# A change to a kernel

A Trainium2 kernel in raw Bass. Each change is traced through the code before it is run; then its result is given, and at the end why.

## The inputs

From the reference program:

~~~python
D_MODEL = 1024
BATCH = 1
SEQ = 512
DEPTH = 2
HEAD_DIM = 64
EPS = 1e-6
LRU_WIDTH = D_MODEL // 2
LRU_BLOCKS = 8
LRU_BLOCK = LRU_WIDTH // LRU_BLOCKS
LRU_CONV = 4
LRU_C = 8.0
SB_HEADS = 8
SB_WIDTH = SB_HEADS * HEAD_DIM
Q_BLOCK = 128
N_EVEN_SPLITS = 5
SWA_HEADS = D_MODEL // HEAD_DIM
SWA_KV_HEADS = 4
SWA_GROUP = SWA_HEADS // SWA_KV_HEADS
WINDOW = 128
D_FF = 2816
FFN_CONV = 3
N_EVEN = (DEPTH + 1) // 2
N_ODD = DEPTH // 2
N_A_LAYERS = DEPTH // 2
N_B_LAYERS = DEPTH - N_A_LAYERS
DIFF_HEADS = D_MODEL // (2 * HEAD_DIM)
DIL_GROUPS = ((128, 1), (512, 4), (2048, 16))
N_GROUPS = len(DIL_GROUPS)
DIL_HEADS = D_MODEL // HEAD_DIM
D_FF_2 = 4 * D_MODEL
ROPE_THETA = 10000.0
BLOCK = 128
LAM_STD = 0.1
_drawn_inputs = setup_inputs
def setup_inputs(seed=0):
    out = dict(first_inputs(seed))
    for name, value in second_inputs(seed + 1).items():
        if name != "x":
            out[name + "_2"] = value
    return out
def setup_inputs(seed=0):
    import zlib
    import numpy as np
    out = dict(_drawn_inputs(seed))
    spreads = {}
    factors = {'norm_mix_g': 6.274,
     'norm_ffn_g': 5.214,
     'ev_ba': 8.0,
     'ev_bx': 8.0,
     'ev_qn_g': 8.0,
     'ev_kn_g': 8.0,
     'od_qn_g': 8.0,
     'od_kn_g': 8.0,
     'od_sinks': 4.042,
     'ffn_conv_b': 6.882,
     'a_norm_2': 2.862,
     'a_q_gain_2': 5.462,
     'a_k_gain_2': 5.428,
     'a_lam_q1_2': 5.415,
     'a_lam_k1_2': 4.597,
     'a_sub_gain_2': 4.603,
     'kv_norm_2': 8.0,
     'kv_k_gain_2': 8.0,
     'b_norm_2': 8.0,
     'b_q_gain_2': 8.0,
     'm_norm_2': 2.729,
     'a_lam_q2_2': 3.791,
     'a_lam_k2_2': 2.979}
    for name, (base, spread) in spreads.items():
        noise = np.random.default_rng([zlib.crc32(name.encode()), seed]).standard_normal(out[name].shape)
        drawn = base * np.exp(spread * noise) if base else spread * noise
        out[name] = __import__('jax').numpy.asarray(drawn.astype(out[name].dtype))
    for name, factor in factors.items():
        out[name] = (out[name] * factor).astype(out[name].dtype)
    return out
~~~

## The kernel

This version passes the check below. Parts that the changes do not touch are left out, as marked.

~~~python
from contextlib import ExitStack
import math
import numpy as np
import concourse.bass as bass
from concourse import mybir
F32 = mybir.dt.float32
F32R = mybir.dt.float32r
BF16 = mybir.dt.bfloat16
ALU = mybir.AluOpType
ACT = mybir.ActivationFunctionType
AX = mybir.AxisListType
P = 128
S = 512
D = 1024
DC = D // P
DH = 64
NB = S // P
# ... lines 18 to 46 left out
        np.eye(P, dtype=np.float32),
# ... lines 48 to 70 left out
    def __init__(self, kind, n, kc, weights, rhs, gain=0, dest=0, rope=False, perm=0, gate=None, source="", layer=0, first=0):
        self.kind, self.n, self.kc, self.weights, self.rhs = kind, n, kc, weights, rhs
# ... lines 73 to 75 left out
        self.products = None
        self.early = self.joint = False
        self.ada = (0, 0, 1)
# ... lines 79 to 82 left out
        self.normed = 0
        self.fold = None
        self.raw_next = None
        self.norm = None
        self.next = None
# ... lines 88 to 95 left out
def program(nc, a, out):
# ... lines 97 to 104 left out
    with ctx:
# ... lines 106 to 108 left out
        MOD = sb("mods", [P, 96])
# ... lines 110 to 123 left out
        raw = [sb(f"w_raw{j}", [P, DC * P]) for j in range(2)]
# ... lines 125 to 177 left out
        PS = ctx.enter_context(nc.psum_tensor("banks", [P, 8 * S], F32))
        bank = [PS[:, j * S:(j + 1) * S] for j in range(8)]
        G = bank[0:2]
        def zt(k, n=1):
            return Z[:, k * S:(k + n) * S] if isinstance(k, int) else Z[:, bass.ds(k * S, n * S)]
        def zrows(rows, k):
            return Z[rows, k * S:(k + 1) * S] if isinstance(k, int) else Z[rows, bass.ds(k * S, S)]
# ... lines 185 to 217 left out
        def dil_low(p, part):
            return past(7 * p + LOW_PARTS.index(part) + 1)
        def ch(t, k, w=S):
            return t[:, k * w:(k + 1) * w] if isinstance(k, int) else t[:, bass.ds(k * w, w)]
        w_raw = [sem("w_raw0"), sem("w_raw1")]
        s_whi, s_wlo, w_scaled = sem("w_hi_ready"), sem("w_lo_ready"), sem("w_scaled")
        gemm = sem("gemm_done")
# ... lines 225 to 234 left out
        n_sq, n_add, n_ss, n_ln, n_rstd, n_t, n_hi, n_lod, n_lop = (
            sem("n_" + n) for n in ("sq", "add", "ss", "ln", "rstd", "t", "hi", "lo_dve", "lo_pool"))
        tile_done, h_sq, h_ss, h_ln, h_rstd, h_cos, h_sin, h_sum, h_out, h_tp, h_take, h_tab, h_v = (
            sem("h_" + n) for n in ("tile_done", "squares", "sums", "log", "rstd", "by_cos", "by_sin", "rope_sum", "normed", "transposed", "taken", "tables", "values_copied"))
# ... lines 239 to 246 left out
        def cols_of(w, k0, kc, first, per):
            def view(i):
                n0 = first + per * i
                c = w[k0:k0 + kc * P, n0:n0 + P] if isinstance(n0, int) else w[k0:k0 + kc * P, bass.ds(n0, P)]
                return c.rearrange("(c p) n -> p c n", p=P)
            return view
        steps = []
        JOINT = False
        def gemm_stage(kind, n, kc, w, rhs, k0=0, first=0, gain=0, dest=0, rope=False, perm=0, gate=None, source=""):
            st = Stage(kind, n, kc, [cols_of(w, k0, kc, first, 2 * P), cols_of(w, k0, kc, first + P, 2 * P)], rhs,
                       gain=gain, dest=dest, rope=rope, perm=perm, gate=gate, source=source)
            steps.append(("gemm", st))
        panels, gain_panels = [], []
        def panel(w, first, dest, normed=0, gain=None, scale=1.0, rope=False, perm=0, fold=None):
# ... lines 261 to 263 left out
            st.normed, st.gain, st.scale, st.index, st.fold = normed, gain, scale, len(panels), fold
            st.norm = current_norm[0]
            st.group = panels[-1].group if panels and steps[-1][1] is panels[-1] else st
            panels.append(st)
            if normed:
                st.gain_index = len(gain_panels)
                gain_panels.append(st)
                Stage.seen["normed tiles"] = st.tiles + NB
            steps.append(("gemm", st))
        norms, sums = [0], [0]
        current_norm, norm_list = [None], []
        class Norm:
            def __init__(self, index, raw, fresh, shift, gain, sum_index):
                self.index, self.raw, self.fresh, self.shift, self.gain, self.sum_index = index, raw, fresh, shift, gain, sum_index
                self.before = DC * sum(not n.raw for n in norm_list)
                self.for_panel = False
                norm_list.append(self)
        def raw_step(gain, fresh=True):
            if fresh:
                sums[0] += 1
            current_norm[0] = Norm(norms[0], True, fresh, None, gain, sums[0])
            if fresh:
                last = [st for kind, st in steps if kind == "gemm"][-1]
                last.squares, last.raw_next = sums[0] - 1, current_norm[0]
            steps.append(("norm", (norms[0], sums[0], None, None, fresh)))
            norms[0] += 1
        def norm_step(scale, shift, fresh=True):
            current_norm[0] = Norm(norms[0], False, fresh, shift, None, sums[0] + 1)
            if fresh:
                sums[0] += 1
                if steps:
                    [st for kind, st in steps if kind == "gemm"][-1].squares = sums[0] - 1
            steps.append(("bar", None))
            steps.append(("norm", (norms[0], sums[0], scale, shift, fresh)))
            norms[0] += 1
        def ffn(layer):
# ... lines 300 to 302 left out
            for c0, n in PARTS:
                st = Stage("ffn", 2 * n, DC, [cols_of(wg, 0, DC, c0 * P, P), cols_of(wu, 0, DC, c0 * P, P)],
                           "h", layer=layer, first=c0)
                steps.append(("gemm", st))
                gemm_stage("down", DC, n, wd, "mid", k0=c0 * P, gate=layer * 48 + 40, source="f")
        def mlp(layer):
            raw_step(lambda c: col("m_norm", c + layer * DC))
            for part in range(FF2 // D):
                gemm_stage("relu", DC, DC, a["m_w_up_2"][layer], "h", first=part * D)
                steps[-1][1].norm = current_norm[0]
                gemm_stage("down", DC, DC, a["m_w_down_2"][layer], "mid", k0=part * D, gate=None, source="r")
# ... lines 314 to 317 left out
        steps.append(("lru", None))
        panel(ev, 2 * LW, 24, S, a["ev_qn_g"], Q_SCALE)
        panel(ev, 3 * LW, 28, S, a["ev_kn_g"])
        panel(ev, 4 * LW, 32)
        steps += [("stick", None), ("mods", 0), ("bar", None)]
# ... lines 323 to 334 stand in the diff
        od = a["od_w_in"][0]
# ... lines 336 to 342 stand in the diff
        qkv = a["a_w_qkv_2"][0]
        for half in range(2):
            panel(qkv, half * S, 4 * half, S, a["a_q_gain_2"], Q_SCALE, rope=True)
# ... lines 346 to 349 left out
        steps.append(("diff", None))
# ... lines 351 to 353 left out
        for half in range(2):
            raw_step(None, fresh=half == 0)
# ... lines 356 to 361 left out
            steps.append(("dil", 4 * half))
# ... lines 363 to 365 left out
        steps.append(("bar", None))
        for (kind, args), (_, st) in zip(steps, steps[1:]):
            if kind == "norm":
                st.early = not norm_list[args[0]].raw
                st.joint = JOINT and st.early and st.kind != "panel"
                assert not st.early or st.base % 2 == 0
        for n, (kind, base) in enumerate(steps):
            if kind == "dil":
                st = next(st for k, st in steps[n:] if k == "gemm")
                st.early, st.after_dil = True, base
            if kind == "diff":
                st = next(st for k, st in steps[n:] if k == "gemm")
                st.early = st.after_diff = True
        stages = [st for k, st in steps if k == "gemm"]
        for s0, s1 in zip(stages, stages[1:] + [None]):
            s0.next_kc, s0.next = s1.kc if s1 else None, s1
# ... lines 382 to 386 left out
        df = {e: sem(f"diff_{e}") for e in ("high_parts", "low_parts", "scores", "neg_max", "probs", "inverted", "ratio", "eps_scaled", "combined", "turned", "taken", "values_added", "squares", "mean_square", "log_mean", "rms_scale", "normed", "output_high", "output_low")}
        stk = {e: sem(f"stick_{e}") for e in ("high_parts", "low_parts", "values_in", "scores", "abs", "exp", "log", "softplus", "suffix_sums", "weights", "values_added", "output_high", "output_low")}
        lam_rows = [tmp[4][:, k * 256:(k + 1) * 256] for k in range(2)]
        def par_rows():
            src = {"a_sub_gain": a["a_sub_gain_2"], "ev_conv_w": a["ev_conv_w"][0].rearrange("j n -> (j n)"),
                   "ffn_conv_w": a["ffn_conv_w"].rearrange("l j n -> (l j n)")}
            for name in PT.at:
                v = src.get(name)
                if v is None:
# ... lines 396 to 405 left out
            for k, (q, kk) in enumerate((("a_lam_q1_2", "a_lam_k1_2"), ("a_lam_q2_2", "a_lam_k2_2"))):
# ... lines 407 to 409 left out
        par_loads = sorted(par_rows(), key=lambda load: load[0])
        n_par = [sum(load[0] == t for load in par_loads) for t in range(PT_TILES + 1)]
        def par_bank(t):
# ... lines 413 to 426 stand in the diff
        def ada_load(sp, part, i):
            q = ada_parts[part]
            if q["before"] + i >= 4:
                sp.wait_ge(s_acc, past(q["before"] + i - 3))
            assert (q["before"] + i) % 4 == i % 4
# ... lines 432 to 438 stand in the diff
            if k:
                dve.wait_ge(s_acc, past(q["before"] + i))
                dve.scalar_tensor_tensor(t, w, cc, t, ALU.mult, ALU.add).then_inc(s_acc, 1)
            else:
                dve.tensor_scalar(t, w, cc, None, ALU.mult).then_inc(s_acc, 1)
        def ada_of(st, l):
            first, n, units = st.ada
            return range(first + n * min(l, units) // units, first + n * min(l + 1, units) // units)
        dv2, s_kzero = sem("dve_start"), sem("k_zero_rows")
# ... lines 448 to 450 left out
        token_norms = [n for n in norm_list if n.raw and any(k == "gemm" and st.kind == "panel" and st.norm is n for k, st in steps)]
        def lows_of(ni):
            if norm_list[ni].raw and not norm_list[ni].fresh:
                return [], DIL_LOWS
            return ([], list(range(DC))) if norm_list[ni].raw or norm_list[ni].shift else (list(range(0, DC, 2)), list(range(1, DC, 2)))
        def low_done(ni, c):
            eng = 0 if c in lows_of(ni)[0] else 1
            before = sum(len(lows_of(n)[eng]) for n in range(ni))
            return (n_lop, n_lod)[eng], before + lows_of(ni)[eng].index(c) + 1
# ... lines 460 to 473 left out
        def tile_ready(eng, st, b):
            if b < NB - 1:
                eng.wait_ge(tile_done, past((NB - 1) * st.index + b + 1))
            else:
                eng.wait_ge(gemm, past(st.base + NB))
# ... lines 479 to 483 left out
        def wide_norms_to(norm):
            return sum(n.fresh and n not in token_norms and n.index <= norm.index for n in norm_list)
        def token_norms_to(norm):
            return sum(n.fresh and n.index <= norm.index for n in token_norms)
        def first_of(norm):
            return [st for st in panels if st.norm is norm][0]
# ... lines 490 to 520 left out
        HEADS = 16
# ... lines 522 to 561 left out
        def _(sp):
# ... lines 563 to 572 left out
            for i in range(4, FIRST * DC):
                first_weights(i)
            sp.dma_start(raw[0][:, :].rearrange("p (c n) -> p c n", n=P), stages[0].weights[0](0)).then_inc(w_raw[0], 16)
            sp.dma_start(Z[:, 0:N_MASK * P], a["masks"]).then_inc(s_masks, 16)
            sp.wait_ge(s_zgate, 1)
            for w, name in enumerate(("ev_wa", "ev_wx")):
# ... lines 579 to 582 left out
            def load(st, i, j):
# ... lines 584 to 586 left out
                sp.dma_start(raw[j][:, 0:st.kc * P].rearrange("p (c n) -> p c n", n=S if st.kind == "panel" else P), st.weights[j](i)).then_inc(w_raw[j], 16)
            for st in stages:
                lo = 0
                if st.normed:
# ... lines 591 to 624 left out
        def _(pool):
            starts(pool, [s_wlo, n_lop, wn["k_other"], df["high_parts"]])
            def diff():
                e = df
                q_hi, _, k_hi, _ = parts("diff")
                last = next(st for st in panels if st.ends == "diff")
                pool.wait_ge(gemm, past(last.base + last.n))
                zero([qk[64:128, 5 * S:6 * S], qk[64:128, 7 * S:8 * S], qk[0:64, 9 * S:10 * S], qk[0:64, 11 * S:12 * S]])
                for h in range(1, 8):
# ... lines 634 to 638 left out
                    for c, (r, t) in enumerate(zip(HALF, k_hi)):
# ... lines 640 to 642 left out
            def window():
                e = wn
                _, _, k_hi, k_lo = parts("window")
                for j in range(4):
                    own, other = j % 2, 1 - j % 2
                    pool.wait_ge(e["scores"], past(4 * j - 4))
                    for n, (done, t) in enumerate((("k_high", k_hi), ("k_low", k_lo))):
# ... lines 650 to 655 left out
            def split(st, i, j):
# ... lines 657 to 659 left out
                pool.tensor_tensor(wlo[j][:, 0:n], raw[j][:, 0:n], whi[j][:, 0:n], ALU.subtract).then_inc(s_wlo, 1)
            def zero_rows(n_bars, kind):
# ... lines 662 to 664 left out
                if kind == "window":
                    todo = [qk[HALF[1 - par], (4 + 4 * par) * S:(8 + 4 * par) * S].rearrange("p (t n) -> p t n", n=2 * S)[:, :, 0:S] for par in range(2)]
                zero(todo)
            def dil(base):
                last = next(st for st in panels if st.first_pair == base)
                by_quarter = [qk[HALF[1 - par], :].rearrange("p (t h l) -> p t h l", h=2, l=P)[:, :, par, :] for par in range(2)]
                pool.wait_ge(gemm, past(last.base + last.n))
# ... lines 672 to 680 left out
            for at_step, (kind, st) in enumerate(steps):
                if kind == "bar":
                    n_bars += 1
                if kind in ("window",):
                    zero_rows(n_bars, kind)
                if kind == "stick":
                    pool.wait_ge(gemm, past(stick_values.base + stick_values.n))
# ... lines 688 to 692 left out
                if kind == "window":
                    window()
                if kind == "norm":
                    ni, _, _, shift, _ = st
                    if ni:
                        split(next(s for k, s in steps[at_step:] if k == "gemm"), 0, 0)
                    for c in lows_of(ni)[0]:
                        norm_low(pool, n_lop, ni, c, shift)
                if kind != "gemm":
                    continue
                split_before = steps[at_step - 1][0] == "norm"
# ... lines 704 to 712 left out
        def run_units(eng, st, do, unroll=False):
# ... lines 714 to 725 left out
            elif n == 4:
# ... lines 727 to 730 left out
        def _(pe):
            starts(pe, [dl[e] for e in ("block_scores", "max_turned", "scores", "values_added")] + [wn[e] for e in ("scores", "turned", "values_added")] + [df[e] for e in ("scores", "turned", "values_added", "mean_square")] + [stk[e] for e in ("scores", "suffix_sums", "values_added")]
                   + [tile_done, h_tp, n_ss, gemm])
# ... lines 734 to 739 left out
            def keep_rate(n):
                for _ in range(n):
                    pe.matmul(bank[3], identb[:, :], maskb[:, 0:S], start=True, stop=True)
            def bar(waits=0):
# ... lines 744 to 746 left out
                keep_rate(waits)
# ... lines 748 to 754 left out
            def turn(st, b):
# ... lines 756 to 758 left out
                for j in range(st.normed // P):
                    mm = pe.transpose(turned(n)[:, j * P:(j + 1) * P], tmp[4 + n % 2][:, j * P:(j + 1) * P], ident)
                mm.then_inc(h_tp, 1)
            def panel(st):
                before = pending[0]
                for l in range(NB):
                    par, u = l % 2, st.base + l
                    pe.wait_ge(s_whi, past(u + 1))
                    for b in range(NB):
                        if l == 0:
                            if st.after_dil is not None and b == NB - 1:
# ... lines 770 to 774 left out
                        for c in range(2):
                            k = 2 * l + c
                            rows = slice(k * S + b * P, k * S + (b + 1) * P)
                            if st.perm and not st.normed:
# ... lines 779 to 791 left out
                        if b == NB - 1:
                            mm.then_inc(gemm, 1)
                        elif l == NB - 1:
# ... lines 795 to 800 stand in the diff
                                pe.wait_ge(h_take, past(st.tiles))
                            if f == 6:
                                dil_turn(st.first_pair)
# ... lines 804 to 811 stand in the diff
                g = f // 2 + 1 if f < 4 else 0
                pe.wait_ge(dl["reduced"], past(8 * p + f - (1 if first else 3)))
                if f == 2:
# ... lines 815 to 833 left out
            def dil_turn(p):
                pe.wait_ge(dl["rows_spread"], past(2 * p + 2))
                if p % NB == 0:
                    pe.wait_ge(dl["reduced"], past(8 * p + 5))
# ... lines 838 to 849 stand in the diff
                hi, lo = {"h": (hhi, hlo), "y": (yhi, ylo), "mid": (mhi, mlo)}[st.rhs]
                def first_two():
                    u = st.base
# ... lines 853 to 856 left out
                    for k in range(st.kc):
                        ready(st, True, "hi", k)
                        for par in range(2):
                            for w in (whi, wlo):
                                pe.matmul(G[par], w[par][:, k * P:(k + 1) * P], hi[:, k * S:(k + 1) * S], start=k == 0 and w is whi, stop=False)
                    for k in range(st.kc):
                        ready(st, True, "lo", k)
                        for par in range(2):
                            mm = pe.matmul(G[par], whi[par][:, k * P:(k + 1) * P], lo[:, k * S:(k + 1) * S], start=False, stop=k == st.kc - 1)
                            if k == st.kc - 1:
                                mm.then_inc(gemm, 1)
                def after_attention(st, g, par, u, e, high, low_before, low):
                    out_low = e["output_low"] if e is df else e["output"]
# ... lines 870 to 880 left out
                    mm.then_inc(gemm, 1)
                def do(this, before):
# ... lines 883 to 888 left out
                    first = isinstance(l, int) and l == 0
                    pe.wait_ge(evac[par], past(half))
                    pe.wait_ge(s_whi, past(u + 1))
                    if first and st.after_dil is not None:
# ... lines 893 to 913 left out
                    mm.then_inc(gemm, 1)
                    if st.products:
                        n = len(st.products[1])
                        products(*st.products, first=n * (u - st.base), n=n)
                    if first and st.kind == "relu" and norm_fresh[0]:
                        norm_fresh[0] = False
                        pe.wait_ge(n_add, past((DC + 1) * st.norm.sum_index))
                        pe.matmul(bank[2], ones, sq_sum, start=True, stop=True).then_inc(n_ss, 1)
                run_units(pe, st, do, unroll=st.products is not None or st.joint)
            def ready(st, first, part, k):
                if not first:
                    return
                high = part == "hi"
# ... lines 927 to 929 left out
                elif st.rhs == "h":
                    done, c = low_done(ni, k)
                    pe.wait_ge(done, past(c))
                elif st.source == "f":
                    pe.wait_ge(f_hi if high else f_lo, past(mid_base["f"] + k + 1))
                elif st.source == "r":
# ... lines 936 to 938 left out
            def norm(ni, si, scale, shift, fresh):
                norm_seen[0] = ni + 1
                norm_fresh[0] = fresh and norm_list[ni].raw
# ... lines 942 to 948 stand in the diff
            pe.wait_ge(s_x, 16)
            def first_square(c):
                pe.wait_ge(n_sq, past(c + 1))
                mm = pe.matmul(bank[2], ones, squares[c % 2], start=c == 0, stop=c == DC - 1)
                mm.then_inc(n_add if c < DC - 1 else n_ss, 1)
# ... lines 954 to 967 left out
            def add_up(sums, block):
                for t in range(DC):
                    c = block * DC + t
                    mm = pe.matmul(sum_column(c), sums[:, t * P:(t + 1) * P], ones[:, 0:1], start=True, stop=True)
                mm.then_inc(s_red, 1)
            def products(part, blocks, first=0, n=None):
                q = ada_parts[part]
                for i in range(first, first + (n or DC * len(blocks))):
                    b, t = blocks[i // DC], i % DC
                    if t == 0 or i == first:
                        pe.wait_ge(s_acc, past(q["before"] + DC * (b + 1)))
                    c = q["blocks"][b] * DC + t
                    mm = pe.matmul(sum_column(c), q["sums"][b][:, t * P:(t + 1) * P], ones[:, 0:1], start=True, stop=True)
                    if t == DC - 1:
                        mm.then_inc(s_red, 1)
            for b in range(FIRST):
# ... lines 984 to 997 left out
            def stick():
                e = stk
                pe.wait_ge(h_take, past(stick_values.tiles))
                def scores(i, par, chunks):
# ... lines 1002 to 1008 left out
                    for kt in chunks:
                        if kt == NB - 1:
                            pe.wait_ge(e["output_low"], past(h - 1))
                        if kt == 2 and par and i:
                            products(0, [i - 1])
# ... lines 1014 to 1052 left out
            def window():
                e = wn
                q_hi, q_lo, k_hi, k_lo = parts("window")
                zero_rows_in(2)
                def scores(h):
                    pair, par, j = h // 2, h % 2, h // 4
                    if par == 0:
                        pe.wait_ge(e["q_low"], past(pair + 1))
                        pe.wait_ge(e["k_low"], past(j + 1))
                        pe.wait_ge(e["k_other"], past(2 * j + 2))
                    if h == 4:
                        zero_rows_in(2)
                    pe.wait_ge(e["probs"], past(h - 2))
                    for b in range(NB):
                        z = window_scores(h, b)
                        qh, ql = (t[pair % 2][:, b * P:(b + 1) * P] for t in (q_hi, q_lo))
                        kh, kl = (t[par][j % 2][:, max(b - 1, 0) * P:(b + 1) * P] for t in (k_hi, k_lo))
                        pe.matmul(z, qh, kh, start=True, stop=False)
                        pe.matmul(z, qh, kl, start=False, stop=False)
# ... lines 1072 to 1074 left out
                def turn(h, half):
                    pe.wait_ge(e["scaled"], past(h + 1))
                    pe.wait_ge(e["taken"], past(2 * h + half))
                    for n, (kb, b) in enumerate(TURNS[4 * half:4 * half + 4]):
# ... lines 1079 to 1092 left out
                for s in range(HEADS + 3):
                    if 2 <= s < HEADS + 2:
                        turn(s - 2, 0)
                    if s + 2 < HEADS:
                        scores(s + 2)
                    if 2 <= s < HEADS + 2:
# ... lines 1099 to 1104 stand in the diff
                    g, par, regions = dil_quad(q)
                    t, n = ST[q % 2], regions[-1][0] + regions[-1][1]
                    qh, ql, kh, kl = dil_q_high(g, p), dil_q_low(g), dil_k_high(g, p), dil_k_low(g, p)
# ... lines 1108 to 1145 left out
                last = next(st for st in panels if st.first_pair == base)
# ... lines 1147 to 1165 left out
            def diff():
                e = df
                last = next(st for st in panels if st.ends == "diff")
# ... lines 1169 to 1197 left out
                def values(h):
                    pe.wait_ge(e["taken"], past(NB * h + NB))
                    pe.wait_ge(e["normed"], past(h))
# ... lines 1201 to 1226 left out
            for at_step, (kind, st) in enumerate(steps):
                if kind == "bar":
                    after = steps[at_step + 1] if at_step + 1 < len(steps) else (None, None)
                    bar(8 if after[0] == "norm" and not norm_list[after[1][0]].raw and at_step else 0)
                elif kind == "norm":
                    norm(*st)
                elif kind == "gemm" and st.kind == "panel":
                    panel(st)
                elif kind == "gemm":
# ... lines 1236 to 1238 left out
                elif kind == "lru":
                    lru()
                elif kind == "mods":
                    continue
                elif kind == "stick":
                    stick()
                elif kind == "diff":
                    diff()
                elif kind == "window":
                    window()
# ... lines 1249 to 1260 left out
        def _(act):
# ... lines 1262 to 1271 left out
            def bar():
# ... lines 1273 to 1285 left out
            def inverse_rms(si):
                wide = sum(n.fresh and n not in token_norms and n.sum_index <= si for n in norm_list)
                act.wait_ge(n_ss, past(si))
# ... lines 1289 to 1314 left out
            def scale_rows(st, l):
# ... lines 1316 to 1319 left out
                for c in range(2):
                    rows = raw[par][:, c * S:(c + 1) * S]
# ... lines 1322 to 1325 left out
            def high(kc, par, u, half, st=None, l=0):
# ... lines 1327 to 1330 left out
                act.wait_ge(gemm, past(u - 1))
                act.activation(whi[par][:, 0:kc * P], raw[par][:, 0:kc * P], ACT.Copy).then_inc(s_whi, 1)
            def square(st, b):
                n, w = st.tiles + b, st.normed
# ... lines 1335 to 1340 left out
            def head_scale(st, b):
                n, H = st.tiles + b, st.normed // DH
# ... lines 1343 to 1345 left out
                if st.norm.raw:
# ... lines 1347 to 1352 left out
            def take(st, b):
                n, J = st.tiles + b, st.normed // P
# ... lines 1355 to 1364 left out
            def copy_values(st, b):
# ... lines 1366 to 1369 left out
                if st.norm.raw:
# ... lines 1371 to 1382 left out
            def following(st, l):
                return (st, l) if l < NB else (st.next, l - NB)
            def token_stats(norm):
                k = token_norms_to(norm)
                act.wait_ge(n_ss, past(norm.sum_index))
                act.activation(token_sums, bank[7][:, 0:2 * NB], ACT.Copy).then_inc(t_copied, 1)
                act.wait_ge(t_copied, past(k))
                act.activation(token_rstd, token_sums, ACT.Ln, bias=eps, scale=1.0 / D).then_inc(t_log, 1)
                act.wait_ge(t_log, past(k))
                act.activation(token_rstd, token_rstd, ACT.Exp, scale=-0.5).then_inc(t_rstd, 1)
            def panel(st):
                if pending[0]:
                    pending[0]()
                    pending[0] = None
                for l in range(NB):
# ... lines 1398 to 1404 stand in the diff
                    if panel_before[0]:
                        panel_rest(panel_before[0], l)
                    if l < 2 or st.next.kind == "panel":
# ... lines 1408 to 1414 left out
                    if st is stick_values and l == 1:
                        stick_q()
                    if st is stick_values and l == 3:
# ... lines 1418 to 1421 left out
                if st.normed:
# ... lines 1423 to 1428 left out
                panel_before[0] = st if st.normed else None
            def post(st, l, par, u, half):
                t = half - st.base // 2
                k = st.kbase + l
                def gelu():
                    act.wait_ge(gemm, past(u + 1))
                    act.activation(zt(4 + l), G[par], ACT.Gelu_apprx_tanh).then_inc(evac[par], 1)
                def ffn():
# ... lines 1437 to 1447 left out
                def down():
# ... lines 1449 to 1455 left out
                    if st.squares is not None:
# ... lines 1457 to 1459 left out
                return {"gelu": gelu, "ffn": ffn, "relu": relu, "down": down}.get(st.kind, lambda: None)
            def gemm_units(st):
                def do(this, before):
                    l, par, u, half = this
                    last = isinstance(l, int) and l == st.n - 1
                    kc = st.next_kc if last else st.kc
                    if kc and not (st.early and isinstance(l, int) and l == 0):
                        high(kc, 1 - par, u + 1, half + par, st.next if last else None)
                    follow = post(st, *before) if before else pending[0]
                    if follow:
                        follow()
                    if st.kind == "relu" and not before and norm_fresh[0]:
# ... lines 1472 to 1477 left out
            def norm(nxt, ni, si, scale, shift, fresh):
                norm_fresh[0] = fresh
                if norm_list[ni].raw:
# ... lines 1481 to 1483 left out
                if fresh and si > 1:
                    inverse_rms(si)
                for c in range(DC):
                    act.wait_ge(n_t, past(norm_list[ni].before + c + 1))
# ... lines 1488 to 1516 left out
            def stick_k():
                act.wait_ge(h_take, past(stick_values.tiles))
                for r, t in zip(HALF, stick_parts(0)[2]):
                    ins = act.activation(t[r, :], zrows(r, 28), ACT.Copy)
                ins.then_inc(stk["high_parts"], 1)
            def stick():
                e = stk
                def high_parts(i):
# ... lines 1525 to 1527 left out
                    for r, t in zip(HALF, k_hi):
# ... lines 1529 to 1568 left out
            def window():
# ... lines 1570 to 1613 left out
            def dil(base):
# ... lines 1615 to 1651 left out
                act.wait_ge(gemm, past(last.base + last.n))
# ... lines 1653 to 1715 left out
            def diff():
# ... lines 1717 to 1736 left out
                def scale(h):
# ... lines 1738 to 1741 left out
                    act.wait_ge(e["normed"], past(h))
                    act.activation(zt(30), zt(29), ACT.Exp, scale=-0.5).then_inc(e["rms_scale"], 1)
                def y_high(h):
                    act.wait_ge(e["normed"], past(h + 1))
                    act.activation(ch(yhi, h), ytile[:, :], ACT.Copy).then_inc(e["output_high"], 1)
                following = next(st for st in panels if st.ends == "diff").next
# ... lines 1748 to 1765 left out
            for at_step, (kind, st) in enumerate(steps):
                if kind == "bar":
                    bar()
                elif kind == "norm":
                    norm(steps[at_step + 1][1], *st)
                elif kind == "gemm" and st.kind == "panel":
                    panel(st)
                elif kind == "gemm":
                    gemm_units(st)
                    other_tables[0] = other_tables[0] or st.kind == "ffn"
                elif kind == "mods":
                    continue
                elif kind == "lru":
                    lru()
                elif kind == "stick":
                    stick()
                elif kind == "diff":
                    diff()
                elif kind == "window":
                    window()
# ... lines 1786 to 1788 left out
        def _(dve):
            starts(dve, [dl[e] for e in ("low", "reduced", "rows_spread", "diagonal", "class_diagonal", "output")]
                   + [wn[e] for e in ("k_low", "q_low", "reduced", "neg_max", "summed", "inverted", "scaled", "output_low")]
                   + [df[e] for e in ("low_parts", "neg_max", "inverted", "ratio", "eps_scaled", "combined", "normed", "output_low")]
# ... lines 1793 to 1795 left out
            def bar():
# ... lines 1797 to 1808 left out
            def add_square(si, c, par):
                dve.wait_ge(n_sq, past(DC * si + c + 1))
                dve.wait_ge(n_add, past((DC + 1) * si + 1 + c))
# ... lines 1812 to 1818 left out
            for i, (b, k) in enumerate(first_order):
# ... lines 1820 to 1853 left out
            def modulation(b0, b1, norms):
                dve.wait_ge(s_red, b1)
                c = slice(b0 * DC, b1 * DC)
                link(dve.tensor_tensor(MOD[:, c], sum_column(b0 * DC, (b1 - b0) * DC), col("ada_b", b0 * DC, (b1 - b0) * DC), ALU.add))
                for layer, w in norms:
                    o = (2 * layer + w) * DC
                    m = layer * 48 + 8 + 24 * w
                    name = ("norm_mix_g", "norm_ffn_g")[w]
                    link(dve.scalar_tensor_tensor(NA[:, o:o + DC], MOD[:, m:m + DC], 1.0, col(name, layer * DC, DC), ALU.add, ALU.mult))
            dve.wait_ge(s_whi, past(1))
            dve.tensor_tensor(wlo[0][:, :], raw[0][:, :], whi[0][:, :], ALU.subtract).then_inc(s_wlo, 1)
            modulation(0, FIRST, [(0, 0)])
            def mods(part):
                if pending[0]:
                    pending[0]()
                pending[0] = None
                if part == 0:
# ... lines 1871 to 1878 stand in the diff
                    dve.scalar_tensor_tensor(ch(hlo, c), ch(xT, c), norm.gain(c), ch(hhi, c), ALU.mult, ALU.subtract).then_inc(n_lod, 1)
                else:
                    dve.tensor_tensor(ch(hlo, c), ch(xT, c), ch(hhi, c), ALU.subtract).then_inc(n_lod, 1)
            def token_stats(norm):
                dve.wait_ge(t_copied, past(token_norms_to(norm)))
                dve.tensor_scalar(token_eps, token_sums[:, 0:NB], EPS / D, EPS * EPS, ALU.mult, ALU.add).then_inc(t_eps, 1)
            def post(st, l, par, u, half):
# ... lines 1886 to 1888 left out
                def conv():
                    dve.wait_ge(gemm, past(u + 1))
# ... lines 1891 to 1897 left out
                def ffn():
                    kf = st.kbase // 2 + t
                    if par == 0:
                        o = st.first
                        w = lambda j: col("ffn_conv_w", t + ((st.layer * 3 + j) * FC + o))
                        dve.wait_ge(gemm, past(u + 1))
# ... lines 1904 to 1911 left out
                    else:
                        dve.wait_ge(gemm, past(u + 1))
# ... lines 1914 to 1918 left out
                def relu():
                    dve.wait_ge(gemm, past(u + 1))
# ... lines 1921 to 1927 left out
                def down():
                    dve.wait_ge(gemm, past(u + 1))
                    dve.wait_ge(evac[par], past(half))
                    x = ch(xT, l)
                    if st.gate is None:
                        dve.tensor_tensor(x, G[par], x, ALU.add).then_inc(evac[par], 1)
                    else:
                        g = MOD[:, st.gate + l:st.gate + l + 1] if isinstance(l, int) else MOD[:, bass.ds(l + st.gate, 1)]
# ... lines 1936 to 1938 left out
                    if st.squares is not None:
                        add_square(st.squares, l, par)
                return {"conv": conv, "ffn": ffn, "relu": relu, "down": down}.get(st.kind, lambda: None)
            def gemm_units(st):
                def do(this, before):
                    follow = post(st, *before) if before else pending[0]
                    if follow:
                        follow()
                    if isinstance(this[0], int) and this[0] == st.n - 1:
                        pending[0] = post(st, *this)
                if st.squares is not None:
                    dve.wait_ge(n_ss, past(st.squares))
                    dve.memset(sq_sum, 0.0).then_inc(n_add, 1)
                if st.ada[1]:
                    for l in range(st.n):
                        this, before = ((m, m % 2, st.base + m, (st.base + m) // 2) for m in (l, l - 1))
                        do(this, before if l else None)
# ... lines 1956 to 1959 left out
            def head_tables(st):
                k = st.gain_index
                g = gain_rows[:, DH * (k % 2):DH * (k % 2 + 1)]
                t = tables[:, S * (k % 2):S * (k % 2 + 1)]
                dve.wait_ge(s_gain[k % 2], 16 * (k // 2 + 1))
                dve.wait_ge(h_out, past(st.tiles - NB))
                if not st.rope:
                    dve.tensor_scalar(t[:, 0:DH], g, st.scale, None, ALU.mult).then_inc(h_tab, 1)
                    return
                half = DH // 2
                by_cos, by_sin = (t[:, 256 * x:256 * (x + 1)].rearrange("p (b o d) -> p b o d", b=NB, o=2) for x in range(2))
                cos, sin = (r.rearrange("p (b d) -> p b d", b=NB) for r in (cos_rows, sin_rows))
                for o in range(2):
                    own, other = (g[:, half * x:half * (x + 1)].rearrange("p (b d) -> p b d", b=1).to_broadcast([P, NB, half]) for x in (o, 1 - o))
                    dve.scalar_tensor_tensor(by_cos[:, :, o, :], cos, st.scale, own, ALU.mult, ALU.mult)
                    ins = dve.scalar_tensor_tensor(by_sin[:, :, o, :], sin, st.scale * (2 * o - 1), other, ALU.mult, ALU.mult)
                ins.then_inc(h_tab, 1)
            def head_tile(st, b):
                n, w, k = st.tiles + b, st.normed, st.gain_index
# ... lines 1979 to 2009 left out
                scale = sums8[:, 24 + 8 * (n % 2):24 + 8 * (n % 2) + H].rearrange("p (h o) -> p h o", o=1).to_broadcast([P, H, DH])
                dve.tensor_tensor(by_head(tmp[4 + n % 2], w), roped, scale, ALU.mult).then_inc(h_out, 1)
            def panel(st):
# ... lines 2013 to 2022 stand in the diff
                    lru_scan(range(2 * st.index, 2 * st.index + 2))
                if st is stick_values:
# ... lines 2025 to 2027 left out
            def norm(ni, si, scale, shift, fresh):
                if norm_list[ni].raw:
# ... lines 2030 to 2072 left out
            def stick_low(i):
# ... lines 2074 to 2078 left out
                for r, high, low in zip(HALF, k_hi, k_lo):
# ... lines 2080 to 2121 left out
            def window():
                e = wn
                q_hi, q_lo, k_hi, k_lo = parts("window")
# ... lines 2125 to 2160 left out
                for s in range(HEADS + 4):
                    if s + 1 < HEADS:
# ... lines 2163 to 2165 left out
                    if 1 <= s < HEADS + 1:
                        scale(s - 1)
                    if s % 2 and s // 2 + 2 < HEADS // 2:
# ... lines 2169 to 2172 left out
            def dil(base):
# ... lines 2174 to 2290 left out
                dve.wait_ge(gemm, past(last.base + last.n))
# ... lines 2292 to 2318 left out
            def diff():
# ... lines 2320 to 2368 left out
                def sub_norm(h):
                    dve.wait_ge(e["rms_scale"], past(h + 1))
                    dve.wait_ge(e["output_low"], past(h))
                    dve.scalar_tensor_tensor(ytile[:, :], bank[7], subg, zt(30), ALU.mult, ALU.mult).then_inc(e["normed"], 1)
# ... lines 2373 to 2448 left out
~~~

## The check

Each version is built for the chip and then run in the instruction-level simulator with its race detector on. The run must end, and the outputs must be finite and agree with the reference within bounds. A version can fail by a data race, a semaphore race, a deadlock, NaN or inf, wrong values, a read of memory that it has not written, or a refusal by the build. The simulator fills memory that was never written with NaN and refuses most reads of bytes that still belong to an earlier tile.

## Change 1, to the kernel above

~~~diff
--- before.py
+++ after.py
@@ -323,12 +323,12 @@
         stick_values = panels[-1]
         gemm_stage("down", 8, DC, a["ev_w_out"][0], "y", gate=16)
         steps[-1][1].after_stick = True
-        steps[-1][1].products, steps[-1][1].ada = (0, [3]), (0, 8, 8)
-        steps.append(("mods", 1))
+        steps[-1][1].ada = (0, 8, 8)
         ffn(0)
+        steps.insert(next(n for n, (k, st) in enumerate(steps) if k == "gemm" and st.kind == "ffn") + 1, ("mods", 1))
         downs = [st for k, st in steps if k == "gemm" and st.kind == "down" and st.rhs == "mid"]
-        for st, blocks, ada in zip(downs, ([0], [1, 2], [3, 4, 5]), ((8, 16, 8), (24, 16, 8), (40, 8, 4))):
-            st.products, st.ada = (1, blocks), ada
+        for st, blocks, ada in zip(downs, ([0], [1], None), ((8, 16, 8), (24, 16, 8), (40, 8, 4))):
+            st.products, st.ada = blocks and (1, blocks), ada
         steps.append(("mods", 2))
         norm_step(lambda c: NA[:, 2 * DC + c:2 * DC + c + 1], lambda c: MOD[:, 48 + c:49 + c])
         current_norm[0].for_panel = True
@@ -336,7 +336,7 @@
         panel(od, 0, 0, S, a["od_qn_g"], Q_SCALE)
         panel(od, S, 4, S, a["od_qn_g"], Q_SCALE)
         panel(od, D, 8, 256, a["od_kn_g"])
-        steps += [("bar", None), ("window", None), ("bar", None)]
+        steps += [("bar", None), ("window", None), ("mods", 3), ("bar", None)]
         gemm_stage("down", 8, DC, a["od_w_out"][0], "y", gate=48 + 16)
         ffn(1)
         raw_step(lambda c: col("a_norm", c))
@@ -413,14 +413,14 @@
             return bank[(0, 1, 3)[t]][:, 0:P]
         FIRST = 2
         def sum_column(c, n=1):
-            t, o = (bank[6], 2 * P) if FIRST * DC <= c < 5 * DC else (bank[7], 0)
+            t, o = (bank[6], 2 * P) if FIRST * DC <= c < 5 * DC else (bank[7], 0) if c < 8 * DC else (bank[4], 0)
             return t[:, o + c:o + c + n]
         first_sum = [zt(14, 2), zt(34, 2)]
         ring_first = [zt(16 + 2 * j, 2) for j in range(8)]
         first_order = [(0, k) for k in range(4)] + [bk for k in range(4) for bk in ((0, k + 4), (1, k))] + [(1, k) for k in range(4, DC)]
         first_done = [max(i for i, (block, _) in enumerate(first_order) if block == b) + 1 for b in range(FIRST)]
         ada_parts = [dict(blocks=range(FIRST, 6), sums=[zt(2 * b, 2) for b in range(4)], ring=[TMP[:, 2 * j * S:(2 * j + 2) * S] for j in range(4)], before=0),
-                     dict(blocks=range(6, 12), sums=[zt(16 + 2 * b, 2) for b in range(6)], ring=[zt(28 + 2 * j, 2) for j in range(4)], before=32)]
+                     dict(blocks=range(6, 12), sums=[zt(16 + 2 * ((b + 4) % 6), 2) for b in range(6)], ring=[zt(28 + 2 * j, 2) for j in range(4)], before=32)]
         def ada_source(block, k, n=1):
             layer, b = divmod(block, 6)
             return a["ada_w"][layer][k * P:(k + 1) * P, b * D:(b + n) * D]
@@ -432,7 +432,7 @@
             sp.dma_start(q["ring"][i % 4], ada_source(q["blocks"][i // DC], i % DC)).then_inc(s_adaw[i % 4], 16)
         def ada_add(dve, part, b, k):
             q = ada_parts[part]
-            t = q["sums"][b] if isinstance(b, int) else zt(2 * b, 2)
+            t = q["sums"][b]
             i = DC * b + k
             dve.wait_ge(s_adaw[k % 4], 16 * (q["before"] // 4 + 2 * b + 1 + k // 4))
             w, cc = q["ring"][k % 4], small[:, 16 + k:17 + k]
@@ -795,6 +795,8 @@
                             mm.then_inc(tile_done, 1)
                         if before and l == 0 and b == 1:
                             turn(before, 0)
+                        if l == 1 and st.norm.raw and st.norm.fresh and st is first_of(st.norm):
+                            token_stats(st.norm, b)
                         if st.first_pair is not None and l in (1, 2):
                             f = NB * (l - 1) + b
                             if f == 0:
@@ -804,8 +806,6 @@
                             dil_fill(st.first_pair, f)
                     if before and l < NB - 1:
                         turn(before, l + 1)
-                    if l == 0 and st.norm.raw and st.norm.fresh and st is first_of(st.norm):
-                        token_stats(st.norm)
                 pending[0] = st if st.normed else None
             def dil_fill(p, f):
                 half, m, first = f % 2, dil_bank(p, f), p % NB == 0
@@ -838,12 +838,13 @@
                 for par in range(2):
                     mm = pe.matmul(dil_turned(p)[:, NB * par:NB * (par + 1)], dil_spread[:, par * P:(par + 1) * P], minus_blocks, start=True, stop=True)
                 mm.then_inc(dl["max_turned"], 1)
-            def token_stats(norm):
+            def token_stats(norm, b):
                 pe.wait_ge(n_add, past((DC + 1) * norm.sum_index))
-                for k in range(2 * NB):
+                for k in range(2 * b, 2 * b + 2):
                     block = sq_sum[:, k * P:(k + 1) * P] if k < NB else by_class(sq_sum)[:, k - NB, :]
                     mm = pe.matmul(bank[7][:, k:k + 1], block, ones[:, 0:1], start=True, stop=True)
-                mm.then_inc(n_ss, 1)
+                if b == NB - 1:
+                    mm.then_inc(n_ss, 1)
             def post(st, l, par, u, half):
                 k = st.kbase + l
             def gemm_units(st):
@@ -942,7 +943,12 @@
                 if fresh and si > 1 and not norm_list[ni].raw:
                     pe.wait_ge(n_add, past((DC + 1) * si))
                     pe.matmul(bank[2], ones, sq_sum, start=True, stop=True).then_inc(n_ss, 1)
-                    keep_rate(12)
+                    if si == 2:
+                        for t in range(DC):
+                            products(0, [3], t, 1)
+                            keep_rate(1)
+                    else:
+                        keep_rate(12)
             pe.wait_ge(s_const, 16)
             pe.wait_ge(s_c, 16)
             pe.transpose(bank[4][:, 0:DC], extra[0:DC, 0:P], ident[0:DC, 0:DC]).then_inc(s_ct, 1)
@@ -1099,6 +1105,8 @@
                         turn(s - 2, 1)
                     if s >= 3:
                         values(s - 3)
+                    if 2 <= s < HEADS + 2:
+                        products(1, [2, 3, 4, 5], 2 * (s - 2), 2)
             def dil(base):
                 e = dl
                 def scores(p, q):
@@ -1398,7 +1406,7 @@
                     kc = st.next_kc if l == NB - 1 else st.kc
                     if kc and not (st.early and l == 0):
                         high(kc, 1 - l % 2, st.base + l + 1, (st.base + l + 1) // 2, *following(st, l + 1))
-                    if l == 0 and st.norm.raw and st.norm.fresh and st is first_of(st.norm):
+                    if l == 2 and st.norm.raw and st.norm.fresh and st is first_of(st.norm):
                         if other_tables[0]:
                             exp_and_ln()
                         token_stats(st.norm)
@@ -1871,8 +1879,10 @@
                     modulation(FIRST, 5, [(0, 1)])
                 elif part == 1:
                     modulation(5, 6, [])
+                elif part == 2:
+                    modulation(6, 8, [(1, 0)])
                 else:
-                    modulation(6, 12, [(1, 0), (1, 1)])
+                    modulation(8, 12, [(1, 1)])
             def raw_low(norm, c):
                 dve.wait_ge(n_hi, past(DC * norm.index + c + 1))
                 if norm.gain:
@@ -2013,10 +2023,11 @@
                 if pending[0]:
                     pending[0]()
                     pending[0] = None
+                if st.normed:
+                    head_tables(st)
                 if st.norm.raw and st.norm.fresh and st is first_of(st.norm):
                     token_stats(st.norm)
                 if st.normed:
-                    head_tables(st)
                     for b in range(NB):
                         head_tile(st, b)
                 if st.index <= 1:
~~~

### Trace

1. Hunks in order.
- Steps: the down after stick loses `products`; ("mods", 1) moves behind the first ffn stage; the ffn(0) downs get products [0], [1], None; ("mods", 3) follows window.
- `sum_column`: c ≥ 64 goes to bank 4. Part 1 sums are rotated over zt 16..27.
- `ada_add`: `t = q["sums"][b]`.
- PE panel: `token_stats` moves from the end of l=0 into l=1, two columns per b, bank 7.
- PE norm: for si == 2, `products(0, [3], t, 1)` alternates with one `keep_rate` matmul (bank 3).
- PE window: two products per s, s=2..17.
- ACT: token_stats moves from l=0 to l=2. DVE mods are split 6..8 and 8..12; DVE `head_tables` goes before `token_stats`.

2. Step list. ffn(0) opens with bar and norm, then its ffn stage. The insert lands at that stage's index plus one, so norm is still followed by its gemm in `zip(steps, steps[1:])`, and Pool's `split_before` still sees "norm". The third tuple gives `None and ...`, hence products None.

3. s_red counts. Blocks 0 and 1 give 2; stick's `products(0, [i - 1])` for i=1..3 gives blocks 2,3,4, so 5. The norm gives block 5, so 6: in `products(0, [3], t, 1)`, i=t, `blocks[i // DC]` is 3, and only t=7 increments. The first and second downs give 7 and 8. In window, i runs over 0..31 (s=2: 0,1; s=9: 14,15; s=17: 30,31), incrementing at 7, 15, 23, 31, to 12. The waits are b1 = 2, 5, 6, 8, 12. Each is reached by PE work issued before anything that depends on it.

4. s_acc counts. Part 0 ends at 32, and `products(0, [3])` waits for past(8*4). Part 1 adds 8 in the stick down, 16, 16 and 8 in the ffn downs, reaching 80. Block [0] needs 40, available from the stick down. Block [1] in the second down needs 48; the first down already brought 56. Window's b=5 needs 80, present after the third down. No cycle appears here.

5. MOD values in time? The ffn(0) down gate is columns 40..47, block 5; mods 1 comes before the first down on the same DVE queue, through `link`. Norm (1,0) needs blocks 6 and 7, written by `modulation(6, 8, [(1, 0)])` before the bar. The od gate at 64 is block 8; norm (1,1) reads m = 80, block 10; gate 88 is block 11. All are written in mods 3, before the bar and the down.

6. Columns. `sum_column(40, 8)` is bank 7, 40..47; `sum_column(48, 16)` is bank 7, 48..63; `sum_column(64, 32)` is bank 4, 64..95. No slice crosses a switch of bank, and writer and reader share the function.

7. Sums in Z. Indices (b+4)%6 give 24, 26, 16, 18, 20, 22: the same twelve tiles as before, disjoint from ring 28..35. Block 0 at zt 24 is first written in the down after stick, with a bar between, which closes stick's reads of that region. Tiles 16..23 now live through window. The od panels have dest 0, 4 and 8, below 16; window's own Z use is left out. Part 0's block 3 at zt 6..7 must live until norm 1; the norm's DVE tiles are left out.

8. `ada_add` with a register b? The list index would fail at build. The gemm path unrolls with Python range, and PE's stick uses Python i in `[i - 1]`, which already indexes `q["blocks"][b]`. The DVE stick call is left out; nothing printed passes a register.

9. Third down and stick down without products: `unroll` becomes false, so PE may loop. DVE still unrolls by `if st.ada[1]`. Waits are absolute counts of u, which the layer 1 downs already use in that form. The body of run_units is partly left out.

10. token_stats. PE l=1 computes k = 0,1 at b=0, 2,3 at b=1, 4,5 at b=2 and 6,7 at b=3, then increments n_ss once. ACT at l=2 first issues `high` for base+3, which waits for the gemm of unit l=1 and no later unit; then it waits for n_ss. PE's l=1 needs whi base+2, issued at ACT l=0. DVE waits for t_copied after `head_tables`, whose wait is on earlier h_out and a gain DMA. Does ACT use token_rstd before l=2? `panel_rest` serves the previous normed panel, and at the first panel of a fresh raw norm none is pending, since a bar or a panel that is not normed comes before it. sq_sum stays intact until then: its next memset waits for `n_ss` past(st.squares).

11. DVE reads bank 7 in mods 1 with no bar after it, while the first down writes products to bank 7, columns 48 up. Are these ordered? DVE runs the pending ffn post, then `modulation(5, 6)`. PE's down unit 0 waits for f_hi, f_lo and evac, then issues products waiting s_acc 40, already met. No printed wait orders PE after that DVE read. Addresses differ (40..47 against 48), so no bytes race. The Trainium skill's PSUM page states that same bank and quadrant at once is a collision even with disjoint columns. Overlap in time: the read covers 8 columns just after the post; PE has at least its last low matmul of 512 columns left after the mid parts arrive, about 200 ns, before a bank 7 write. If the final f_lo comes from that post, the read is likely finished. The producing lines are left out, so this stays an open risk rather than a certain failure.

12. Bank 4 in window: products use start=True, which clears bits over the whole bank, harmful only to an open group there; they are issued after complete score, turn and value blocks of PE. Whether another engine reads bank 4 then rests on `window_scores` and the turn and value banks, left out. The DVE read in mods 3 waits for s_red 12, and a bar follows.

13. Norm si == 2: products write bank 7 while ACT reads bank 2; `keep_rate` keeps to bank 3. The operands are the same kinds as before, fp32 sums against `ones[:, 0:1]`, legal for PE.

14. Weighing: counts, columns and values close. The riskiest new access is DVE's bank 7 read in mods 1 beside the first down's products; disjoint columns and the matmul that comes first make trouble unlikely. Next is bank 4 in window, undecidable from printed lines. Should it fail, a data race by bank would come first. The forecast is a pass.

Verdict before the run: it passes the check (chance of passing: 69 in 100).

### Result

The version failed with a data race.

~~~text
PsumBankConflict: PSUM bank conflict (core 0): PE WRITE(banks) and the earlier DVE READ(banks) both use PSUM bank 7, partitions 0-31, and nothing orders them: the earlier instruction is DVE instruction #315 and engine PE is only synchronized with DVE instructions through #314.
Prior Instruction I-21458 : DVE TensorTensor wait:S[ada_reduced]>=6 out=[dt.float32@mods_set+40:[[96, 128], [1, 8]]] in=[dt.float32@banks_set+3624:[[4096, 128], [1, 8]], dt.float32@params_set+40:[[384, 128], [1, 8]]] op=AluOpType.add  update:S[dve_start]++1
Current Instruction I-4135 :  PE Matmult wait:S[ada_sums]>=56 out=[dt.float32@banks_set+3632:[[4096, 128], [1, 1]]] in=[dt.float32@ones_r_set:[[128, 128], [1, 1]], dt.float32@Z_set+12288:[[18432, 128], [1, 128]]] start_tensor_calc=True stop_tensor_calc=True tile_size=(128, 128) tile_position=(0, 0) 
~~~

## Trying a fix

Step 11 found this: `modulation(5, 6, [])` is DVE #315 (`mods_set+40`, `banks_set+3624`), and the first down's product is the PE write (`banks_set+3632`, column 48). PE is synchronized only through #314, likely the pending ffn post's end, so the read must precede that post.

~~~diff
--- before.py
+++ after.py
@@ -1873,7 +1873,7 @@
             modulation(0, FIRST, [(0, 0)])
             def mods(part):
-                if pending[0]:
+                if pending[0] and part != 1:
                     pending[0]()
-                pending[0] = None
+                    pending[0] = None
                 if part == 0:
                     modulation(FIRST, 5, [(0, 1)])
~~~

For part 1 the bank 7 read now precedes the last ffn post, which the down's `do` still runs at l=0 through `pending[0]`. PE's first down unit needs that post's output before its products, so the read is ordered. The wait for `s_red` 6 depends only on the earlier norm, so no cycle arises and no count moves. The remaining risk is a hidden second fault, such as bank 4 in window or the moved `token_stats`. Chance of passing: 77 in 100.

The patched version failed with a data race.

~~~text
PsumBankConflict: PSUM bank conflict (core 0): PE WRITE(banks) and the earlier Activation READ(banks) both use PSUM bank 4, partitions 0-31, and nothing orders them: the earlier instruction is Activation instruction #528 and engine PE is only synchronized with Activation instructions through #525. Two engines may not access one 2048-byte PSUM bank within the same 32-partition quadrant at the same time, reads included and whether or not their bytes overlap (here partitions 0-127 on Activation and 0-127 on PE): the bank is one single-ported RAM per partition and the hardware does not arbitrate. On trn2 the NEFF runs to completion and NRT reports TRAINIUM_NC_ERROR_TYPE_PSUM_COLLISION (NRT_EXEC_COMPLETED_WITH_ERR, code 1004), a colliding read can return corrupted data and a colliding Activation or DVE write is mostly dropped; measured for every pairing of a PE write, an Activation read or write and a DVE read or write in one block, clean across quadrants and across banks. Order the two with a semaphore wait, or put them on different banks. (neuron-cc's scheduler fences such pairs, in a p
~~~

### A second try, on top of the first

The first fault is gone; another that it hid shows. The message, cut before its instruction lines, has PE writing bank 4 after Activation #528 read it, with PE synchronized only through #525. The only PE writes that the change moved to bank 4 are window's `products(1, [2, 3, 4, 5], 2 * (s - 2), 2)`, through `sum_column` for c from 64. They follow each step's score, turn and value blocks and wait only for `s_acc`, already met. So #528 is likely a window read of scores, turned tiles or values. The products must precede the first score, behind the bar, and `modulation(8, 12, [(1, 1)])` must read bank 4 before scores reuse it. Moving ("mods", 3) before window does that: `scores(0)` waits for `q_low` and `k_low`, DVE signals likely issued after it.

~~~diff
--- before.py
+++ after.py
@@ -337,5 +337,5 @@
         panel(od, S, 4, S, a["od_qn_g"], Q_SCALE)
         panel(od, D, 8, 256, a["od_kn_g"])
-        steps += [("bar", None), ("window", None), ("mods", 3), ("bar", None)]
+        steps += [("bar", None), ("mods", 3), ("window", None), ("bar", None)]
         gemm_stage("down", 8, DC, a["od_w_out"][0], "y", gate=48 + 16)
         ffn(1)
@@ -1061,4 +1061,5 @@
                 q_hi, q_lo, k_hi, k_lo = parts("window")
                 zero_rows_in(2)
+                products(1, [2, 3, 4, 5])
                 def scores(h):
                     pair, par, j = h // 2, h % 2, h // 4
@@ -1106,6 +1107,4 @@
                     if s >= 3:
                         values(s - 3)
-                    if 2 <= s < HEADS + 2:
-                        products(1, [2, 3, 4, 5], 2 * (s - 2), 2)
             def dil(base):
                 e = dl
~~~

All 32 products now stand between the bar and `scores(0)`, and `s_red` still reaches 12. DVE waits for that before window; PE's products need only `s_acc` 80, already reached, so no cycle appears. The read ends before DVE gives the low parts that `scores(0)` needs. What stays open is whether the left-out bar code orders PE after every panel read of bank 4, and whether the moved `token_stats` hides another fault. Chance of passing: 72 in 100.

The patched version passed the check.

The check passes, so both reported pairs are now ordered, though not run on a chip. The patch cures them: the bank 7 read precedes the pending post, and the products write bank 4, and DVE reads it, before window's scores. That PE waits for that post, and that `q_low` and `k_low` follow `modulation`, was guessed from left-out lines. That Activation #528 is a read in window was inferred too, since the second message is cut before its instruction lines. The patch gives up spreading the products through window. The word "must" in both tries is too strong: a PE wait on `dve_start` could order the first pair instead, and the second message itself names a semaphore wait or another bank. The PE wait on `dve_start` was not run.

## Why change 1 failed

The conflict rule goes by bank and 32-partition quadrant, even where columns are disjoint; the Trainium skill's PSUM page states it. A wait that reports sums finished before a PSUM read was issued does not report that read finished. In the passing kernel `("mods", 1)` stood before `ffn(0)`, whose `norm_step` appends a bar between that read and the down.

The second fault falls under the same rule, with Activation as the reader. Before the change blocks 8 to 11 were summed in the ffn downs, in bank 7, so none of these writes stood among window's steps.

On a chip an overlap would raise `PSUM_COLLISION` and mostly corrupt the read. Whether either pair overlaps in time was not run.

The trace in hindsight. Step 11 found the exact pair and wrote that "No printed wait orders PE after that DVE read", with the bank rule beside it. It then weighed a time gap ("about 200 ns") and called the read "likely finished". The check asks for an order, and a duration supplies none; the 200 ns was also taken without establishing the operand type or rate. Step 14 set "disjoint columns" beside the timing argument, though the rule quoted in step 11 gives disjoint columns no weight, and so forecast a pass.

Step 5 is right that MOD is written in time. The counts in steps 3, 4 and 6 hold.

The second place, bank 4 in window, was a fault too. Step 12 saw that it turned on whether another engine reads bank 4 then, and left that open with the banks unseen; step 14 ranked it second. What the printed lines did show is that those products wait only on `s_acc`, so they bring no order of their own against any reader. The patched version passed with them moved before the first score.

To carry over. When a PSUM access moves past a barrier, or in among another engine's accesses, look for a wait, or a chain of waits and queue order, that orders the two on the same bank and quadrant, reads included and even at other columns. If none exists, count it as a race, whatever the estimated time gap.
